# A change to a kernel

A Trainium2 kernel in Tile. Each change is traced through the code before it is run; then its result is given, and at the end why.

## The inputs

From the reference program:

~~~python
D_MODEL = 1024
BATCH = 1
SEQ = 1024
DEPTH = 1
DEC_BATCH = 1
DEC_SEQ = 64
PAST_LEN = 512
CHUNK = 64
Q_BLOCK = 128
D_MIX = D_MODEL
D_ATTN = D_MIX // 2
D_SSM = D_MIX - D_ATTN
N_HEADS = 8
QK_NOPE = 64
QK_ROPE = 32
V_DIM = D_ATTN // N_HEADS
KV_LORA = 256
Q_LORA = 768
ROPE_THETA = 10000.0
SSM_GROUP = 16
N_SSM_GROUPS = D_SSM // SSM_GROUP
SSM_STATE = 64
D_FF = 4 * D_MODEL
D_IN = Q_LORA + KV_LORA + QK_ROPE + D_SSM
SPLITS = (Q_LORA, Q_LORA + KV_LORA, Q_LORA + KV_LORA + QK_ROPE)
SOFTMAX_SCALE = (QK_NOPE + QK_ROPE) ** -0.5
EPS = 1e-6
NEG_INF = -1e30
kernel_name = "hybrid_mla_s5_streaming_step"
_first_inputs = setup_inputs
_narrow_inputs = setup_inputs
~~~

The reference program's inputs, by name, type and shape:

~~~text
x_prompt: float32 [1, 1024, 1024]
x_sample: float32 [1, 64, 1024]
cache_kv_latent: float32 [1, 1, 512, 256]
cache_k_rope: float32 [1, 1, 512, 32]
state_ssm_re: float32 [1, 1, 32, 64]
state_ssm_im: float32 [1, 1, 32, 64]
g_mix: float32 [1, 1024]
w_in: float32 [1, 1024, 1568]
g_q_a: float32 [1, 768]
w_q_up: float32 [1, 768, 768]
g_kv_a: float32 [1, 256]
w_kv_up: float32 [1, 256, 1024]
a_re: float32 [1, 32, 64]
a_im: float32 [1, 32, 64]
log_step: float32 [1, 32]
b_re: float32 [1, 32, 64, 16]
b_im: float32 [1, 32, 64, 16]
c_re: float32 [1, 32, 16, 64]
c_im: float32 [1, 32, 16, 64]
d_skip: float32 [1, 512]
w_glu: float32 [1, 512, 512]
g_attn_out: float32 [1, 512]
g_ssm_out: float32 [1, 512]
w_out: float32 [1, 1024, 1024]
g_mlp: float32 [1, 1024]
w_up: float32 [1, 1024, 4096]
w_down: float32 [1, 4096, 1024]
g_final: float32 [1024]
~~~

## The kernel

This version passes the check below. Parts that the changes do not touch are left out, as marked.

~~~python
import math
from contextlib import ExitStack
import numpy as np
import concourse.bass as bass
import concourse.tile as tile
from concourse import mybir
from concourse._compat import with_exitstack
F32 = mybir.dt.float32
F32R = mybir.dt.float32r
I32 = mybir.dt.int32
AF = mybir.ActivationFunctionType
ALU = mybir.AluOpType
PSUM = bass.MemoryType.PSUM
NT = 1088
# ... lines 15 to 17 left out
CH = [(0, 384), (384, 384), (768, 320)]
EPS = 1e-6
# ... lines 20 to 23 left out
def tile_hybrid_step(ctx: ExitStack, tc: tile.TileContext, I: dict, O: dict):
    nc = tc.nc
    act, dve, pool, pe = nc.scalar, nc.vector, nc.gpsimd, nc.tensor
    const = ctx.enter_context(tc.tile_pool(name="const", bufs=1))
    pages = ctx.enter_context(tc.tile_pool(name="pages", bufs=NPAGE))
    pp_ = ExitStack()
    psum = pp_.enter_context(tc.tile_pool(name="psum", bufs=4, space=PSUM))
    def pg(shape, name, dt=F32):
        return pages.tile(shape, dt, tag="pg", name=name)
    ps1 = psum
    def psb(name):
        return ps1.tile([128, 512], F32, tag="b", name=name)
    def psa(name):
        return ps1.tile([128, 2, 512], F32, tag="a", name=name, bufs=2)
    def lo_sub(eng, out, src, hi):
        eng.tensor_tensor(out, src, hi, op=ALU.subtract)
    def f(ap):
        return ap.bitcast(F32)
    ident = const.tile([128, 128], F32, name="ident")
# ... lines 43 to 45 left out
    g_at, g_ss, g_ml, g_fi = gains[:, 16:20], gains[:, 20:24], gains[:, 24:32], gains[:, 32:40]
# ... lines 47 to 49 left out
    act.activation(hpi, ones, AF.Copy, scale=math.pi / 2)
# ... lines 51 to 55 left out
    def tok_tiles(c0, n):
        return [(i, min(128, NT - 128 * i)) for i in range(c0 // 128, (c0 + n + 127) // 128)]
    def col_sums(ps, sq, c0, n, base=0):
        for i, m in tok_tiles(c0, n):
            pe.matmul(ps[:m, i:i + 1], lhsT=sq[:, 128 * i - base:128 * i - base + m], rhs=ones, start=True, stop=True)
    def rsqrt_col(out, ps, dim, tmp, pre=None, eps=EPS):
        v, t = tmp
        if pre is None:
            dve.tensor_scalar(v, ps, 1.0 / dim, eps, op0=ALU.mult, op1=ALU.add)
        else:
            dve.scalar_tensor_tensor(v, ps, 1.0 / dim, pre, op0=ALU.mult, op1=ALU.mult)
            dve.tensor_scalar(v, v, EPS, None, op0=ALU.add)
        act.activation(out, v, AF.Sqrt)
        dve.reciprocal(out, out)
        dve.tensor_tensor(t, out, out, op=ALU.mult)
        dve.scalar_tensor_tensor(t, t, -0.5, v, op0=ALU.mult, op1=ALU.mult)
        dve.scalar_tensor_tensor(out, t, 1.5, out, op0=ALU.add, op1=ALU.mult)
    def rows_from(dst, col, c0, n, name):
        ps = psb(name)
        for i, m in tok_tiles(c0, n):
            pe.transpose(ps[:, 128 * i - c0:128 * i - c0 + m], col[:m, i:i + 1].to_broadcast([m, 128]), ident[:m, :m])
        act.copy(dst, ps[:, :n])
# ... lines 78 to 88 left out
    ph1t = pt_.enter_context(tc.tile_pool(name="ph1t", bufs=1))
# ... lines 90 to 104 left out
    def mm_u(half, ps, i, kt):
        if i < 8:
            lh = xh[kt // 2][:, kt % 2, 128 * i:128 * i + 128]
            ll = xl[kt // 2][:, kt % 2, 128 * i:128 * i + 128]
        else:
            lh, ll = xsh[:, kt], xsl[:, kt]
        w = wu_pg[half][kt // 4]
        rh, rl = w[:, 0, kt % 4], w[:, 1, kt % 4]
# ... lines 113 to 117 left out
        wr = st([128, 4, 272], f"wur{half}{k}")
# ... lines 119 to 128 left out
        c0 = 16 * half
# ... lines 130 to 152 left out
    def cq_evac(mt, ci, ps):
        c0, n = CH[ci]
# ... lines 155 to 157 left out
        else:
            s_ = ph1t.tile([128, 384], F32, name=f"sqq{mt}_{ci}", tag="sqt", bufs=2)
            act.activation(s_[:, :n], ps[:, :n], AF.Square)
            pool.tensor_tensor(sq_q[:, c0:c0 + n], sq_q[:, c0:c0 + n], s_[:, :n], op=ALU.add)
    def mm_x1(ps, w, c0, n, kt):
        lh, ll = w[0][:, 128 * kt:128 * kt + 128], w[1][:, 128 * kt:128 * kt + 128]
        rh, rl = xh[kt // 2][:, kt % 2, c0:c0 + n], xl[kt // 2][:, kt % 2, c0:c0 + n]
# ... lines 165 to 175 left out
    def square(kt):
# ... lines 177 to 179 left out
        else:
            sq = st([128, NT], f"sq{kt}")
# ... lines 182 to 184 left out
    for kt in range(8):
# ... lines 186 to 205 left out
        act.activation(xhk, xr, AF.Copy, scale=g_mix[:, kt:kt + 1])
# ... lines 207 to 211 left out
        for ci, (c0, n) in enumerate(CH):
# ... lines 213 to 221 left out
    for ci in [2, 0, 1]:
# ... lines 223 to 227 left out
    if NF == 5:
        psx = psb("psx")
    col_sums(psx, sqacc, 0, NT)
# ... lines 231 to 233 left out
    for q, c in ((slice(0, 128), slice(0, 8)), (slice(0, 64), slice(8, 9)), (slice(0, 128), slice(9, 10))):
        rsqrt_col(rcol[q, c], psx[q, c], 1024, [t[q, c] for t in ctmp])
    pool.tensor_tensor(xsr, xsr, g_mix[:, :, None].to_broadcast([128, 8, 128]), op=ALU.mult)
    act.copy(xsh, xsr)
    lo_sub(dve, xsl, xsr, f(xsh))
# ... lines 239 to 249 left out
    for i in range(NF, 9):
# ... lines 251 to 253 left out
        ps = psb(f"pu{i}")
        for kt in range(8):
# ... lines 256 to 258 left out
    nc.sync.dma_start(sp, I["ssm"][:, 0:608])
    spb = raw1([128, 512], "spb")
    nc.sync.dma_start(spb, I["ssm"][:, 608:1120])
# ... lines 262 to 266 left out
    nc.sync.dma_start(iot, I["iot"])
# ... lines 268 to 279 left out
    def stt(out, a, s, b, o1, o2):
        dve.scalar_tensor_tensor(out, a, s, b, op0=o1, op1=o2)
    def exp_small(y):
# ... lines 283 to 287 left out
        stt(r, n, -0.693359375, yc, ALU.mult, ALU.add)
        stt(r, n, 2.12194440e-4, r, ALU.mult, ALU.add)
        dve.tensor_scalar(q, r, 1.0 / 5040, None, op0=ALU.mult)
        for k in (720, 120, 24, 6, 2, 1):
            stt(q, q, 1.0 / k, r, ALU.add, ALU.mult)
# ... lines 293 to 295 left out
        stt(e2, q, 1.0, ei.bitcast(F32), ALU.add, ALU.mult)
        return e2
    def round_(out, a, scale=None):
        if scale is None:
            ts2(out, a, MAGIC, MAGIC, ALU.add, ALU.subtract)
        else:
            ts2(out, a, scale, MAGIC, ALU.mult, ALU.add)
            dve.tensor_scalar(out, out, MAGIC, None, op0=ALU.subtract)
    dt = exp_small(ls)
    y_ = small()
    tt(y_, ar, dt, ALU.mult)
    mag = exp_small(y_)
# ... lines 308 to 313 left out
    stt(rr, kk, -C1, ang, ALU.mult, ALU.add)
    stt(rr, kk, -C2, rr, ALU.mult, ALU.add)
    stt(rr, kk, -C3, rr, ALU.mult, ALU.add)
# ... lines 317 to 320 left out
    act.activation(cs, ab, AF.Sin, bias=hpi, scale=-1.0)
# ... lines 322 to 360 left out
    dve.reciprocal(den, den)
# ... lines 362 to 371 left out
    cfr_b = cfr[:, :, None].to_broadcast([128, 16, 16])
    cfi_b = cfi[:, :, None].to_broadcast([128, 16, 16])
# ... lines 374 to 385 left out
    def ssm_pair(p):
# ... lines 387 to 389 left out
        for table, n, (xr_, xi_), raw, ra, rb in (
                (pwr, 4, (Bb[:, 0, p], Bb[:, 1, p]), Wr, slice(0, 2), slice(1, 3)),
                (pw, 5, (c_re[:, p], c_im[:, p]), Hr, slice(0, 3, 2), slice(1, 4, 2))):
            for k, x, rows in ((0, xr_, ra), (2, xi_, rb)):
                pool.tensor_tensor(pr[:, k:k + 2, :n], x[:, None, None, :].to_broadcast([128, 2, n, 16]),
                                   table[:, rows, p][:, :, :, None].to_broadcast([128, 2, n, 16]), op=ALU.mult)
            for g in range(2):
                q = slice(64 * g, 64 * g + 64)
                pool.tensor_tensor(raw[q, :, :, 16 * g:16 * g + 16], pr[q, 0:2, :n], pr[q, 2:4, :n], op=ALU.subtract)
        yield
        pk = psb(f"pk{p}")
        for r in range(2):
            pe.transpose(pk[:, 128 * r:128 * r + 128], Wr[:, r].rearrange("p t c -> p (t c)"), ident)
# ... lines 403 to 412 left out
        lo_sub(dve, Wl, pk[:, 0:256], f(Wh))
        kk = par[:32, 1600:1856].rearrange("p (r c) -> p r c", r=2)
        act.copy(kk[:, 0], pk[:32, 256:384])
        lo_sub(dve, kk[:, 1], pk[:32, 256:384], f(kk[:, 0]))
# ... lines 417 to 419 left out
        lo_sub(pool, Hl.rearrange("p (r c) -> p r c", r=2), Hr[:, :, 1:5].rearrange("p r l c -> p r (l c)"),
               f(Hh).rearrange("p (r c) -> p r c", r=2))
        act.copy(Uh, Up)
        lo_sub(pool if '2' in AB else dve, Ul, Up, f(Uh))
# ... lines 424 to 426 left out
        act.activation(rt, iot, AF.Identity, scale=0.0, bias=rho[:, p:p + 1])
        act.activation(rt[:, 256:257], iot[:, 0:1], AF.Copy, scale=0.0)
# ... lines 429 to 432 left out
        act.activation(tA, iot, AF.Copy, scale=fhp)
        act.activation(tB, iot, AF.Copy, scale=fhp, bias=MAGIC)
        stt(tA, tB, MAGIC, tA, ALU.subtract, ALU.subtract)
        stt(tA, iot, nfl[:, p:p + 1], tA, ALU.mult, ALU.add)
        act.activation(tB, tA, AF.Copy, bias=MAGIC)
        stt(tA, tB, MAGIC, tA, ALU.subtract, ALU.subtract)
        act.activation(tab[:, 0], tA, AF.Sin, scale=6.2831850)
        act.activation(tab[:, 1], tA, AF.Sin, scale=-6.2831850)
        act.activation(tB, tA, AF.Abs)
        act.activation(tab[:, 2], tB, AF.Sin, bias=hpi, scale=-6.2831850)
        yield
        V = psa(f"V{p}")
# ... lines 445 to 451 left out
        sin_c, cos_c = tab[:, 0:2, 1:], tab[:, 2, 1:][:, None, :].to_broadcast([128, 2, 271])
# ... lines 453 to 457 left out
        act.activation(A[:, :, 0], iot[:, 0:2], AF.Copy, scale=0.0)
# ... lines 459 to 467 left out
        lo_sub(pool if '3' in AB else dve, Sl, A, f(Sh))
        yield
        Y = psb(f"Y{p}")
# ... lines 471 to 474 left out
        for j, (lh, rh) in enumerate(ops):
            pe.matmul(Y[:, 0:272], lhsT=lh, rhs=rh, start=(j == 0), stop=(j == len(ops) - 1))
        stt(Up, Up, dsk[:, p:p + 1], Y[:, 0:272], ALU.mult, ALU.add)
# ... lines 478 to 481 left out
    def ssm_done(n):
        return ssm_next[0] >= n and not any(p < n for p, _ in ssm_live)
    def tick(n=1):
        for _ in range(n):
# ... lines 486 to 490 left out
            for group in (ssm_live, others):
                for g in list(group):
                    try:
                        next(g[1])
# ... lines 495 to 500 left out
    def stats_q():
        psq = psb("psq")
        col_sums(psq, sq_q, 0, NT)
        dve.tensor_tensor(rx2, rcol, rcol, op=ALU.mult)
        for q, c in ((slice(0, 128), slice(0, 8)), (slice(0, 64), slice(8, 9))):
            rsqrt_col(rc2[q, c], psq[q, c], 768, [t[q, c] for t in ctmp], rx2[q, c])
            dve.tensor_tensor(rc2[q, c], rc2[q, c], rcol[q, c], op=ALU.mult)
        for out, s_ in ((qsc, SCALE), (qsn, -SCALE)):
            dve.tensor_scalar(out, rc2[:, 0:9], s_, None, op0=ALU.mult)
# ... lines 510 to 513 left out
    w_nxt = load_split(I["w_a"][3], 1024, "wa1")
    for i in range(9):
        ps = psb(f"pv{i}")
        for kt in range(8):
# ... lines 518 to 524 left out
    def split_cq(kt):
# ... lines 526 to 530 left out
        lo_sub(pool if str(kt) in '5' else dve, cql[kt // 2][:, kt % 2], src, f(cqh[kt // 2][:, kt % 2]))
    latr = [None, None]
    for mt in range(1, 8):
        w_cur = w_nxt
        if mt < 7:
            w_nxt = load_split(I["w_a"][(mt + 3) % 8], 1024, f"wa{mt + 1}")
        else:
            w_nxt = load_split(I["w_q"][0], 768, "wq0")
# ... lines 539 to 547 left out
        if mt < 7:
            for ci, (c0, n) in enumerate(CH):
                ps = psb(f"pq{mt}_{ci}")
# ... lines 551 to 557 left out
        else:
            pt = [psb(f"pq{mt}_{ci}") for ci in range(3)]
            for kt in range(8):
                for ci, (c0, n) in enumerate(CH):
                    mm_x1(pt[ci], w_cur, c0, n, kt)
            for ci, (c0, n) in enumerate(CH):
                act.copy(latr[1][:, c0:c0 + n], pt[ci][:, :n])
                tick(T1)
    for kt in range(6):
        if not (SPM and kt < 2):
            split_cq(kt)
    def mm_q(ps, w, c0, n, kt):
        lh, ll = w[0][:, 128 * kt:128 * kt + 128], w[1][:, 128 * kt:128 * kt + 128]
        rh, rl = cqh[kt // 2][:, kt % 2, c0:c0 + n], cql[kt // 2][:, kt % 2, c0:c0 + n]
        pe.matmul(ps[:, :n], lhsT=lh, rhs=rh, start=(kt == 0), stop=False)
        pe.matmul(ps[:, :n], lhsT=lh, rhs=rl, start=False, stop=False)
        pe.matmul(ps[:, :n], lhsT=ll, rhs=rh, start=False, stop=(kt == 5))
    def stats_kv():
        pskv = psb("pskv")
        for ci, (c0, n) in enumerate(CH):
            s2 = ph1t.tile([128, 384], F32, name=f"s2{ci}", tag="sqt", bufs=2)
            s3 = ph1t.tile([128, 384], F32, name=f"s3{ci}", tag="sqt", bufs=2)
            act.activation(s2[:, :n], latr[0][:, c0:c0 + n], AF.Square)
            act.activation(s3[:, :n], latr[1][:, c0:c0 + n], AF.Square)
            pool.tensor_tensor(s2[:, :n], s2[:, :n], s3[:, :n], op=ALU.add)
            col_sums(pskv, s2, c0, n, c0)
        for q, c in ((slice(0, 128), slice(0, 8)), (slice(0, 64), slice(8, 9))):
            rsqrt_col(rc3[q, c], pskv[q, c], 256, [t[q, c] for t in ctmp], rx2[q, c])
            dve.tensor_tensor(rc3[q, c], rc3[q, c], rcol[q, c], op=ALU.mult)
    def latent(ci):
        c0, n = CH[ci]
        skv = ph1t.tile([128, 384], F32, name=f"skv{ci}", tag="sqt", bufs=2)
        rows_from(skv[:, :n], rc3, c0, n, f"pskvr{ci}")
        for mt in range(2):
            z = latr[mt][:, c0:c0 + n]
            stt(z, z, g_kv[:, mt:mt + 1], skv[:, :n], ALU.mult, ALU.mult)
            nc.sync.dma_start(O["lat"][:, mt, c0:c0 + n], z)
            act.copy(lat_h[:, mt, c0:c0 + n], z)
            lo_sub(pool, lat_l[:, mt, c0:c0 + n], z, f(lat_h[:, mt, c0:c0 + n]))
# ... lines 597 to 605 left out
    yT = [None, None]
    YO = [8, 0, 1, 2, 3, 4, 5, 6, 7]
    def y_out(j):
        yT[j] = pg([128, 2, NT], f"yT{j}")
        for i in YO:
            yk = ph1t.tile([128, 8, 32], F32, name=f"yk{j}_{i}", tag="sqt", bufs=2)
# ... lines 612 to 619 left out
            pt = psb(f"pyt{j}_{i}")
            for k in range(2):
                pe.transpose(pt[:, 128 * k:128 * k + 128],
                             yk.rearrange("p q c -> p (q c)")[:, 128 * k:128 * k + 128], ident)
            yield
            if i < 8:
                act.activation(yT[j][:, :, 128 * i:128 * i + 128], pt[:, 0:256].rearrange("p (k c) -> p k c", k=2),
                               AF.Gelu_apprx_tanh)
            else:
                for k in range(2):
                    act.activation(yT[j][:, k, 1024:1088].rearrange("p (t c) -> p t c", c=16),
# ... lines 631 to 634 left out
    for mt in range(6):
# ... lines 636 to 638 left out
        if mt < 5:
            w_nxt = load_split(I["w_q"][mt + 1], 768, f"wq{mt + 1}")
        else:
            w_nxt = load_split(I["w_k"], 1024, "wk_")
        if mt == 0:
            pt = [psb(f"pqn{mt}_{ci}") for ci in range(3)]
            for kt in range(6):
                for ci, (c0, n) in enumerate(CH):
# ... lines 647 to 650 left out
        if mt in (0, 2):
# ... lines 652 to 655 left out
        for ci, (c0, n) in enumerate(CH):
            if mt == 0:
                ps = pt[ci]
            else:
                ps = psb(f"pqn{mt}_{ci}")
# ... lines 661 to 669 left out
    def rotate():
        for c0, n in CH[::-1]:
            c = slice(c0, c0 + n)
            ca, ta = (st([128, 2, 384], f"{x}{c0}")[:, :, :n] for x in ("ca", "ta"))
            nc.sync.dma_start(ca, I["qcs"][:, :, c])
            yield
            pool.tensor_tensor(ta, ca, rot[0][:, c][:, None, :].to_broadcast([128, 2, n]), op=ALU.mult)
            dve.tensor_tensor(ca, ca, rot[1][:, c][:, None, :].to_broadcast([128, 2, n]), op=ALU.mult)
# ... lines 678 to 687 left out
            lo_sub(pool, qrl[:, :, c0:c0 + m], ta[:, :, 0:m], f(qrh[:, :, c0:c0 + m]))
    def rotated_sample(ta):
        ps = psb("pqr1")
        for j in range(2):
            pe.transpose(ps[:64, 128 * j:128 * j + 128], ta[:, j], ident)
# ... lines 693 to 697 left out
        ps = psb("pqr2")
        for h in range(8):
            pe.transpose(ps[:32, 64 * h:64 * h + 64], X[:, 32 * h:32 * h + 32], ident[:64, :64])
        act.copy(QK[0:32, 576:1088], ps[:32])
        act.copy(QK[64:96, 576:1088], ps[:32])
        lo_sub(dve, QK[32:64, 576:1088], ps[:32], f(QK[0:32, 576:1088]))
# ... lines 704 to 708 left out
    wvh, wvl = load_split(I["w_v"], 1024, "wv_")
    vn = ph1.tile([64, 4, 2, 128], F32R, name="vn")
    clr = raw1([128, 2, 512], "clr")
    nc.sync.dma_start(clr, I["cl"])
    def mm_kv(o, ops, k):
        (lh, ll), (rh, rl) = ops
        pe.matmul(o, lhsT=lh, rhs=rh, start=(k == 0), stop=False)
        pe.matmul(o, lhsT=lh, rhs=rl, start=False, stop=False)
        pe.matmul(o, lhsT=ll, rhs=rh, start=False, stop=(k == 1))
    def w_kv(kt, mt):
        col = 256 * mt + 128 * kt
        return wkh[:, col:col + 128], wkl[:, col:col + 128]
# ... lines 721 to 724 left out
    lo_sub(pool, cl[:, 1], clr, f(cl[:, 0]))
    kc = [pg([128, 4, 512], f"kc{r}", F32R) for r in range(2)]
    for mt in range(4):
        ps = psb(f"pkc{mt}")
        for kt in range(2):
            mm_kv(ps, (w_kv(kt, mt), (cl[:, 0, kt], cl[:, 1, kt])), kt)
        act.copy(kc[0][:, mt], ps)
        lo_sub(dve, kc[1][:, mt], ps, f(kc[0][:, mt]))
# ... lines 733 to 738 left out
    l4r = pw[:, 0, :, 4][:, :, None].to_broadcast([128, 16, 2])
    l4i = pw[:, 1, :, 4][:, :, None].to_broadcast([128, 16, 2])
# ... lines 741 to 756 left out
    nc.sync.dma_start(mraw, I["mrow"])
    act.copy(mrow, mraw)
    def rope_keys():
        for z in (kT_h, kT_l):
            pool.memset(f(z[0:32, 1]), 0.0)
        for g in range(2):
            pkr = psb(f"pkr{g}")
            for i in range(4):
                pe.transpose(pkr[:32, 128 * i:128 * i + 128], kr[:, 4 * g + i], ident)
            yield
            for r0, b in ((64, 0), (32, 1)):
                o = slice(512 * g, 512 * g + 512)
                act.copy(kT_h[r0:r0 + 32, b, o], pkr[:32])
                lo_sub(dve, kT_l[r0:r0 + 32, b, o], pkr[:32], f(kT_h[r0:r0 + 32, b, o]))
            yield
    kp, vp = [None, None], [None, None]
    def keys(mt, ci):
        c0, n = CH[ci]
        ps = psb(f"pk_{mt}_{c0}")
        for kt in range(2):
# ... lines 777 to 779 left out
        if n > m:
            act.copy(kn[0][:, mt], ps[:, m:n])
            lo_sub(dve, kn[1][:, mt], ps[:, m:n], f(kn[0][:, mt]))
    def values_new(i):
        ps = psb(f"pv{i}")
        m = 64 if i == 8 else 128
        for kt in range(2):
            c = slice(128 * i, 128 * i + m)
# ... lines 788 to 793 left out
    def split_v(v, ps):
        z = ps.rearrange("p (k c) -> p k c", k=4)
        act.copy(v[:, :, 0], z)
        lo_sub(dve, v[:, :, 1], z, f(v[:, :, 0]))
# ... lines 798 to 804 left out
    for mt in range(4):
# ... lines 806 to 814 left out
    def head_rows(h):
        if h % 2 == 0:
            return slice(0, 64), 64, slice(0, 96)
        return slice(64, 128), 32, slice(0, 128)
    def load_v(src, nj, name, h, rows=128, dst=None, j0=0):
        if VHP and rows == 128 and nj == 8:
            (pool if VHP == 1 else dve).tensor_copy(dst[:rows, j0:j0 + nj, 0:64], src)
        else:
            act.copy(dst[:rows, j0:j0 + nj, 0:64], src)
        lo_sub(pool, dst[:rows, j0:j0 + nj, 64:128], src, f(dst[:rows, j0:j0 + nj, 0:64]))
    staged = {}
    NMP = 0; STP = 1; VHP = 2
    def stage(mt):
        out = []
        for src, x in ((qn, "q"), (kp, "k")):
# ... lines 830 to 835 left out
            lo_sub(dve if STP == 3 and mt > 0 else pool, t[:, 1, 0:NP], z, f(t[:, 0, 0:NP]))
            out.append(t)
        staged[mt] = out
    for j in range(2):
        for b in range(2):
            rn, c = slice(64 * b, 64 * b + 64), slice(64 * b, 64 * b + 64)
            src, o = qn[j][rn, :, NP:NT], slice(2 * j, 2 * j + 2)
            act.copy(qs[0][rn, o, c], src)
            lo_sub(pool, qs[1][rn, o, c], src, f(qs[0][rn, o, c]))
# ... lines 845 to 847 left out
    for r0 in (0, 32):
        for a in range(2):
            nc.sync.dma_start(ckr[r0:r0 + 32, a, 32 * a:32 * a + 256], I["ckr"][:, 256 * a:256 * a + 256])
    pkr = psb("pkrs")
    pe.transpose(pkr[:32, 0:128], kr[:, 8], ident)
# ... lines 853 to 859 left out
    lo_sub(dve, KR[64:96], ckr[0:32], f(KR[0:32]))
    def sample_pair(mt):
        S = psa(f"Ss{mt}")
# ... lines 863 to 876 left out
        act.activation(Pt.rearrange("p (a c) -> p a c", a=2), Sf, AF.Exp, bias=nm, scale=qsc[:, 8:9],
                       accum_out=rs[:, 8, mt:mt + 1])
        rv = rs[:, 8, mt:mt + 1]
        dve.reciprocal(rv, rv)
        yield
        PT = [st([128, 5, 128], f"PTs{x}{mt}", F32R) for x in "hl"]
        tr = psb(f"trs{mt}")
        tn = psb(f"trn{mt}")
        for j in range(4):
            c0 = 320 * (j // 2) + 128 * (j % 2)
            pe.transpose(tr[:, 128 * j:128 * j + 128], Pt[:, c0:c0 + 128], ident)
        pe.transpose(tn[:64, 0:128], Pt[:, 256:320], ident)
        for q, j, src in ((slice(0, 128), slice(0, 4), tr.rearrange("p (j q) -> p j q", j=4)),
                          (slice(0, 64), slice(4, 5), tn[:64, None, 0:128])):
            act.copy(PT[0][q, j], src)
            lo_sub(dve, PT[1][q, j], src, f(PT[0][q, j]))
        yield
        po = psb(f"pos{mt}")
# ... lines 895 to 902 left out
        for b in range(2):
            rn = slice(64 * b, 64 * b + 64)
            act.activation(o[rn, 0:64], po[rn, 64 * b:64 * b + 64], AF.Copy, scale=rv[rn])
            stt(o[0:64, 64 * b:64 * b + 64], po[rn, 128 + 64 * b:192 + 64 * b], rv[rn], o[rn, 0:64], ALU.mult, ALU.add)
        yield
        pt = psb(f"pot{mt}")
        pe.transpose(pt[:, 0:64], o[0:64], ident[:64, :64])
# ... lines 910 to 913 left out
    def hpump():
# ... lines 915 to 919 left out
        for g in list(heads):
# ... lines 921 to 923 left out
            try:
                next(g[0])
# ... lines 926 to 930 left out
    def direct(h):
        rn = head_rows(h)[0]
        for z, (hi, lo) in ((qn[0], (qT_h[h], qT_l[h])), (kp[0], (kT_h[:, h], kT_l[:, h]))):
            act.copy(hi[rn], z[rn, 0, 0:NP])
            lo_sub(dve if h == 0 else pool, lo[rn], z[rn, 0, 0:NP], f(hi[rn]))
    def rope_queries(h):
        _, r0, _ = head_rows(h)
# ... lines 938 to 952 left out
    for mt in range(4):
        for ci in range(2):
# ... lines 955 to 961 left out
    for i in range(4):
        ps = psb(f"pvc{i}")
        c = slice(128 * i, 128 * i + 128)
        for kt in range(2):
# ... lines 966 to 977 left out
    while h < 4 or heads:
# ... lines 979 to 983 left out
        elif len(heads) == 0 or NV == 1:
            next(nv, None)
# ... lines 986 to 990 left out
    for _ in nv:
        pass
# ... lines 993 to 996 left out
    aT = [pg([128, 2, NT], "aT0"), None]
# ... lines 998 to 1012 left out
    def head_load(h):
        rn, r0, rk = head_rows(h)
        b, mt = h % 2, h // 2
# ... lines 1016 to 1019 left out
        for x, (hi, lo) in enumerate(((qT_h[b], qT_l[b]), (kT_h[:, b], kT_l[:, b]))):
            for j, dst in enumerate((hi, lo)):
# ... lines 1022 to 1026 left out
    def scores(h, i):
        _, _, rk = head_rows(h)
        b = h % 2
        W = 128 * (i + 1)
        S = psb(f"S{h}_{i}")[:, None, :] if i in SB else psa(f"S{h}_{i}")
        q = slice(128 * i, 128 * i + 128)
# ... lines 1033 to 1046 left out
        Pt = p2([128, NP], F32, f"P{h}_{i}", "P", 3)
        return Pt, lambda: act.activation(Pt[:, 0:W], Sf, AF.Exp, bias=nm, scale=qsc[:, i:i + 1], accum_out=rs[:, i, h:h + 1])
    def transposes(h, i, Pt, PTh, PTl):
        c = slice(128 * (i % 2), 128 * (i % 2) + 128)
        for j0 in range(0, i + 1, 4):
            nj = min(4, i + 1 - j0)
            tr = psb(f"tr{h}_{i}_{j0}")
            for j in range(nj):
                pe.transpose(tr[:, 128 * j:128 * j + 128], Pt[:, 128 * (j0 + j):128 * (j0 + j) + 128], ident)
            src = tr[:, 0:128 * nj].rearrange("p (j q) -> p j q", q=128)
            act.copy(PTh[:, j0:j0 + nj, c], src)
            lo_sub(dve, PTl[:, j0:j0 + nj, c], src, f(PTh[:, j0:j0 + nj, c]))
    def values(h, g, PTh, PTl, vh):
        po = psb(f"po{h}_{g}")
        nj = 2 * g + 2
        c = slice(0, 256)
# ... lines 1063 to 1067 left out
        kt = h // 2
        r = slice(64 * (h % 2), 64 * (h % 2) + 64)
        o = aT[kt // 2][r, kt % 2, 256 * g:256 * g + 256]
# ... lines 1071 to 1073 left out
    sq_a = const.tile([128, NT], F32, name="sq_a", tag="sqc")
    def squares(kt, c0, n):
        a = aT[kt // 2][:, kt % 2, c0:c0 + n]
        if kt == 0:
            act.activation(sq_a[:, c0:c0 + n], a, AF.Square)
        else:
            t = p2([128, 512], F32, f"sa{kt}_{c0}", "ri", 2)
            act.activation(t[:, :n], a, AF.Square)
            pool.tensor_tensor(sq_a[:, c0:c0 + n], sq_a[:, c0:c0 + n], t[:, :n], op=ALU.add)
    def norm_pair(kt):
        dve.reciprocal(rinv[:, :, 2 * kt:2 * kt + 2], rs[:, 0:8, 2 * kt:2 * kt + 2])
        ri = []
        for g in range(2):
            ri.append(p2([128, 512], F32, f"ri{kt}_{g}", "ri", 2).rearrange("p (i h c) -> p i h c", i=4, h=2))
            pool.tensor_copy(ri[g], rinv[:, 4 * g:4 * g + 4, 2 * kt:2 * kt + 2][:, :, :, None].to_broadcast([128, 4, 2, 64]))
        yield
        for g in range(2):
            ps = psb(f"pri{kt}_{g}")
            for i in range(4):
                pe.transpose(ps[:, 128 * i:128 * i + 128], ri[g][:, i].rearrange("p h c -> p (h c)"), ident)
            a = aT[kt // 2][:, kt % 2, 512 * g:512 * g + 512]
# ... lines 1095 to 1097 left out
    def sample_out(j):
        act.copy(aT[j][:, :, 1024:1088], aS[:, 2 * j:2 * j + 2])
# ... lines 1100 to 1106 left out
    glu_in = []
    def glu_load():
        for j in range(2):
            h_, l_ = pg([128, 2, NT], f"yh{j}", F32R), pg([128, 2, NT], f"yl{j}", F32R)
            for k in range(2):
                act.copy(h_[:, k], yT[j][:, k])
                lo_sub(pool, l_[:, k], yT[j][:, k], f(h_[:, k]))
                yield
            w = pg([128, 2, 1024], f"wg{j}", F32R)
            split_w(p2([128, NP], F32, f"wgr{j}", "P", 3), w, I["w_glu"][j], "a", "p")
            glu_in.append((h_, l_, w))
            yield
    def back(n):
        h, i, Pt = pend.pop(0)
        if i % 2 == 0:
            k = ORD.index(i) // 2 % 2
            PTs[h, i // 2] = [pg([128, 8, 256], f"PT{x}{h}_{i}", F32R) if k else
                              p2([128, NBS[0], 256], F32R, f"PT{x}{h}_{i}", f"PT{x}", 1) for x in "hl"]
            for z in PTs[h, i // 2]:
                pool.memset(f(z[:, i + 1, 0:128]), 0.0)
        transposes(h, i, Pt, *PTs[h, i // 2])
        ready.append((h, i))
    def flush():
        for g in list(later):
            try:
                next(g)
            except StopIteration:
                later.remove(g)
        while ready:
            h, i = ready.pop(0)
            if i % 2 == 1:
                values(h, i // 2, *PTs.pop((h, i // 2)), vhs[h])
            if h % 2 == 1 and i == ORD[7]:
                later.append(norm_pair(h // 2))
    ready, later = [], []
    GS, GM = 48, 1
    for n, (h, i) in enumerate(items):
        ip = n % 8
        if ip == 2 and h % 2 == 1 and h < 7:
            stage(h // 2 + 1)
        if ip == 4 and h < 7:
            vhs[h + 1] = head_load(h + 1)
        if (h, ip) == (4, 0):
            aT[1] = pg([128, 2, NT], "aT1")
            sample_out(1)
        if n == GS:
            gl = glu_load()
        if n > GS and n % GM == 0:
            next(gl, None)
        Pt, ex = scores(h, i)
        pend.append((h, i, Pt))
        if len(pend) > LAG:
            back(n)
            flush()
        ex()
    while pend:
        flush()
        back(0)
    while ready or later:
        flush()
    pb.close()
    pr_.close()
    pq_.close()
    pc = ExitStack()
    ph3 = pc.enter_context(tc.tile_pool(name="ph3", bufs=1))
    def rq(shape, name, dt=F32):
        return ph3.tile(shape, dt, name=name, tag="rq", bufs=6)
    def t384(name):
        return rq([128, 512], name)
    def wr4(shape, name, dt=F32):
        return ph3.tile(shape, dt, name=name, tag="wr", bufs=4)
    def wo4(shape, name, dt=F32):
        return ph3.tile(shape, dt, name=name, tag="wo", bufs=6)
    def load3(src, name, kind, he="a", le="p"):
        if kind == "p":
            w = pg([128, 2, 1024], name, F32R)
            split_w(wo4([128, 1024], name + "r"), w, src, he, le)
            return [w[:, x] for x in range(2)]
        w = [wr4([128, 1024], f"{name}{x}", F32R) for x in "hl"]
        raw = wo4([128, 1024], name + "r")
        nc.sync.dma_start(raw, src)
# ... lines 1188 to 1224 stand in the diff
                z = src[kt // 2][:, kt % 2, c0:c0 + n]
                stt(z, z, gain[:, kt:kt + 1], rows[:, c0:c0 + n], ALU.mult, ALU.mult)
                hh_ = hi[kt // 2][:, kt % 2, c0:c0 + n]
                if str(kt) in NHE[name]:
                    dve.tensor_copy(hh_, z)
                else:
                    act.copy(hh_, z)
                lo_sub(pool if str(kt) in NLE[name] else dve, lo[kt // 2][:, kt % 2, c0:c0 + n], z, f(hh_))
            yield
    WHE, WLE = '02', '2357'
    def wo_load(kt):
# ... lines 1236 to 1262 stand in the diff
    psum = ctx.enter_context(tc.tile_pool(name="psum2", bufs=4, space=PSUM))
    dram = ctx.enter_context(tc.tile_pool(name="spill", bufs=1, space=bass.MemoryType.DRAM))
    def psa(name):
        return psum.tile([128, 2, 512], F32, tag="a", name=name)
    def psb(name):
        return psa(name)[:, 0]
    def rows_from(dst, col, c0, n, name):
        ps = psb(name)
        for i, m in tok_tiles(c0, n):
            pe.transpose(ps[:, 128 * i - c0:128 * i - c0 + m], col[:m, i:i + 1].to_broadcast([m, 128]), ident[:m, :m])
        act.copy(dst, ps[:, :n])
    live = []
    def pump(n=1):
        for _ in range(n):
            for g in list(live):
                try:
                    next(g)
                except StopIteration:
                    live.remove(g)
    def wo_part(w, zh, zl_, c, t, mp):
        c0 = NH * t + NC * c
        ps = psa(f"pw{c}{t}_{mp}")
        for k in range(2):
            m_ = slice(128 * (2 * mp + k), 128 * (2 * mp + k) + 128)
            o = ps[:, k, :NC]
            for kt in range(4):
                rh, rl = zh[kt // 2][:, kt % 2, c0:c0 + NC], zl_[kt // 2][:, kt % 2, c0:c0 + NC]
                pe.matmul(o, lhsT=w[kt][0][:, m_], rhs=rh, start=(kt == 0), stop=False)
                pe.matmul(o, lhsT=w[kt][0][:, m_], rhs=rl, start=False, stop=False)
                pe.matmul(o, lhsT=w[kt][1][:, m_], rhs=rh, start=False, stop=(kt == 3))
        o = hp[c][t][:, 2 * mp:2 * mp + 2]
# ... lines 1294 to 1302 stand in the diff
        wo2.extend(wo_load(4 + kt) for kt in range(4))
    wo2 = []
    parts = [(c, t) for c in range(2) for t in range(2)]
    order = [(c, t, mp) for mp in range(4) for c, t in parts]
    for c, t, mp in order[:2]:
        wo_part(wo, ah, al, c, t, mp)
    live.append(ssm_norm())
    for c, t, mp in order[2:]:
        wo_part(wo, ah, al, c, t, mp)
    while live:
        pump()
    SEQ = "XYXYXZX"
    GO = [1, 2, 3, 4, 5, 6, 7, 0]
    SETS = [(0, 1), *((n,) for n in range(2, 16)), (0, 1), *((16 + 2 * g + jp,) for g in GO for jp in range(2))]
    def w_stream():
        raws = {}
        def load(j):
            if j < len(SETS) and j not in raws:
                raws[j] = [[wr4([128, 2, 512], f"wr{j}_{n}{y}") for y in range(2)] for n in SETS[j]]
                for y in range(2):
                    for n, raw in zip(SETS[j], raws[j]):
                        nc.sync.dma_start(raw[y], (I["w_up"][n] if n < 16 else I["w_dn"][n - 16])[:, y:y + 3:2])
        for j, ns in enumerate(SETS):
            load(j)
            ss = [ph3.tile([128, 512], F32, name=f"ws{j}_{n}", tag="ws", bufs=2) for n in ns]
            for i in range(7):
                for n, raw, s_ in zip(ns, raws[j], ss):
                    a11, a12, a21, a22 = (raw[q % 2][:, q // 2] for q in range(4))
                    src = s_
                    if i == 0:
                        src = a11
                    elif i == 1:
                        dve.tensor_tensor(s_, a21, a22, op=ALU.add)
                    elif i == 2:
                        dve.tensor_tensor(s_, s_, a11, op=ALU.subtract)
                    elif i == 3:
                        dve.tensor_tensor(s_, a12, s_, op=ALU.subtract)
                    elif i == 4:
                        dve.tensor_tensor(a21, a11, a21, op=ALU.subtract)
                        src = a21
                    else:
                        src = (a12, a22)[i - 5]
                    if i == 6 and j == len(SETS) - 1:
                        w = const.tile([128, 2, 512], F32R, name=f"wl{j}_{i}", tag="sqc")
                    else:
                        w = wo4([128, 2, 512], f"wl{j}_{n}_{i}", F32R)
                    act.copy(w[:, 0], src)
                    late = j > 0 and len(ns) > 1 and i in (2, 4) and n == 0
                    lo_sub(dve if late else pool, w[:, 1], src, f(w[:, 0]))
                    if i == (2 if len(ns) == 1 else 4) and n == ns[-1] and len(SETS[min(j + 1, len(SETS) - 1)]) == 1:
                        load(j + 1)
                    yield w
            del raws[j]
    wst = w_stream()
    ahead = []
    def w_next():
        w = ahead.pop(0)
        ahead.extend([x for x in [next(wst, None)] if x is not None])
        return w
    hs = dram.tile([128, 8, NT], F32, name="hs")
    rd = [dram.tile([2, 128, 7, NH], F32, name=f"rd{g}") for g in range(8)]
    TT = 68
    col = [ph3.tile([128, 8], F32, name=f"col{j}") for j in range(4)]
    Hop = [[], []]
    def sums(sq, name):
        ps = psb(name + "s")
        for t in range(2):
            for j in range(4):
                pe.matmul(ps[:TT, 4 * t + j:4 * t + j + 1], lhsT=sq[:, t, TT * j:TT * j + TT], rhs=ones,
                          start=True, stop=True)
        return ps
    def inv_rows(ps, name):
        rsqrt_col(col[0][:TT], ps[:TT, 0:8], 1024, [t[:TT] for t in col[1:3]])
        yield
        pr_ = psa(name + "r")
        for t in range(2):
            for j in range(4):
                pe.transpose(pr_[:, t, TT * j:TT * j + TT], col[0][:TT, 4 * t + j:4 * t + j + 1].to_broadcast([TT, 128]),
                             ident[:TT, :TT])
        rows = rq([128, 2, NC], name + "rows")
        act.copy(rows, pr_[:, :, :NC])
        return rows
    nsq = []
    def norm_sq(c, t, mp, part):
        if mp == 1:
            part[c, t] = rq([128, 4, NC], f"ns{c}{t}a")
            act.activation(part[c, t], hp[c][t][:, 0:4], AF.Square)
        elif mp == 3:
            s1, s2 = part[c, t], rq([128, 4, NC], f"ns{c}{t}b")
            act.activation(s2, hp[c][t][:, 4:8], AF.Square)
# ... lines 1393 to 1396 left out
            c0 = NH * t + NC * c
            nc.sync.dma_start(hs[:, :, c0:c0 + NC], hp[c][t])
    def mlp_norm(c):
        sq = nsq[c]
        rows = yield from inv_rows(sums(sq, f"n{c}"), f"n{c}")
        yield
        def quarter(k, t):
            for kt in range(4 * k, 4 * k + 4):
                z = hp[c][t][:, kt]
                stt(z, z, g_ml[:, kt:kt + 1], rows[:, t], ALU.mult, ALU.mult)
            return hp[c][t][:, 4 * k:4 * k + 4]
        def operand(src, le):
            h = pg([128, 2, 4, NC], f"ho{c}_{len(Hop[c])}", F32R)
            act.copy(h[:, 0], src)
            lo_sub(le, h[:, 1], src, f(h[:, 0]))
# ... lines 1412 to 1436 left out
    def three(o, l, r, first, last):
        (lh, ll), (rh, rl) = l, r
        pe.matmul(o, lhsT=lh, rhs=rh, start=first, stop=False, skip_group_check=True)
        pe.matmul(o, lhsT=lh, rhs=rl, start=False, stop=False, skip_group_check=True)
        pe.matmul(o, lhsT=ll, rhs=rh, start=False, stop=last, skip_group_check=True)
    def up_product(w, o, i, c, first):
        for kt in range(4):
# ... lines 1444 to 1446 left out
    def relu2(z):
        stt(z, z, 0.0, z, ALU.max, ALU.mult)
    def up_evac(i, o, z):
# ... lines 1450 to 1455 left out
        else:
            z = z(0, 1)
            act.activation(z, o, AF.Relu)
            stt(z, o, 0.0, z, ALU.max, ALU.mult)
    def up_sums(b, parts):
        g, k = b // 2, b % 2
        rc, re = rq([128, 2, NH], f"rc{b}"), rq([128, 2, NH], f"re{b}")
# ... lines 1463 to 1474 left out
    for _ in range(4):
        ahead.append(next(wst))
# ... lines 1477 to 1485 left out
    def rr_load(n):
        for m in range(rr_n[0], min(n + 1, 56)):
            g, i = divmod(m, 7)
            rrs[m] = rq([128, 2, NH], f"rr{g}_{i}")
# ... lines 1490 to 1492 left out
    def t_stream():
        for g in range(8):
            Top[g] = []
            for i in range(7):
                rr_load(7 * g + i + 1)
                z = rrs.pop(7 * g + i)
                h = pg([128, 2, 2, NH], f"to{g}_{i}", F32R)
                act.copy(h[:, 0], z)
                lo_sub(dve, h[:, 1], z, f(h[:, 0]))
# ... lines 1502 to 1505 left out
    def up_pair(c):
        rt = [hold[:, s_] if c == 0 else rq([128, 2, 2, NC], f"rb{s_}") for s_ in range(2)]
        made = {}
        for i, x in enumerate(SEQ):
            first = x not in made
            if first:
                made[x] = psa(f"{x}p{c}")
            for s_ in range(2):
# ... lines 1514 to 1516 left out
                o = made[x][:, s_, :NC]
                up_product(w, o, i, c, first)
                up_evac(i, o, lambda k, q: rt[s_][:, k, q])
            pump()
            if c == 1 and 1 <= i < 5:
                next(tst)
        return rt
    def up_set(b):
        rt = [rq([128, 2, NH], f"r{x}{b}") for x in "ab"]
        made = {}
        for i, x in enumerate(SEQ):
            w = w_next()
            first = x not in made
            if first:
                made[x] = psa(f"{x}{b}")
# ... lines 1532 to 1537 left out
        for _ in up_sums(b, [(slice(0, NH), [t[:, q] for t in rt for q in range(2)])]):
            pass
# ... lines 1540 to 1543 left out
    def pair_sums():
        for s_ in range(2):
            yield from up_sums(s_, [(c_, [t[:, k, q] for k in range(2) for q in range(2)])
                                    for c_, t in ((slice(0, NC), hold[:, s_]), (slice(NC, NH), rt[s_]))])
            yield
    live.append(pair_sums())
    q4 = [[pg([128, 4, NH], f"q{k}{t}") for t in range(2)] for k in range(2)]
    begun = set()
    def residual(k, t, h):
        z = rq([128, 2, NH], f"rs{k}{t}{h}")
        j = 4 * k + 2 * h
        nc.sync.dma_start(z, hs[:, j:j + 2, NH * t:NH * t + NH])
# ... lines 1556 to 1571 left out
    for g in range(8):
        for jp in range(2):
# ... lines 1574 to 1576 left out
            for i, x in enumerate(SEQ):
                w = w_next()
                while g == 0 and jp == 0 and len(Top[0]) < min(7, i + 2):
                    next(tst)
                for jl in range(2):
                    first = (x, jl) not in made
                    if first:
                        made[x, jl] = psa(f"d{x}{g}{jp}{jl}")
# ... lines 1585 to 1588 left out
                if (jp == 0 and i >= 3) or (jp == 1 and i < 3):
                    next(tst, None)
# ... lines 1591 to 1595 left out
    ws = [w_next() for _ in range(7)]
    sqp = rq([128, 2, 2, NC], "sqp")
    rows = rq([128, 2, 2, NC], "frows")
# ... lines 1599 to 1602 left out
    def products(i, c, jls=(0, 1)):
        x = SEQ[i]
        if x not in made[c]:
            made[c][x] = psa(f"d{x}7{c}")
        for jl in jls:
            dn_product(ws[i], made[c][x][:, jl, :NC], 7, i, jl, c, i == SEQ.index(x))
    def take(i, c, jls=slice(0, 2)):
        (k, t), = TAKE[i]
        z = chunk(k, t, c, slice(2 + jls.start, 2 + jls.stop))
        dve.tensor_tensor(z, made[c][SEQ[i]][:, jls, :NC], z, op=ALU.add)
    def early(c, t):
        z = rq([128, 2, 2, NC], f"fp{c}{t}")
        for k in range(2):
            act.activation(z[:, k], chunk(k, t, c, slice(0, 2)), AF.Square)
        pool.tensor_tensor(z[:, 0], z[:, 0], z[:, 1], op=ALU.add)
        pool.tensor_tensor(sqp[:, c, t], z[:, 0, 0], z[:, 0, 1], op=ALU.add)
    def square_f(c, t, k, js=slice(0, 2)):
        if (c, t, k) not in fs:
            fs[c, t, k] = wr4([128, 2, NC], f"fs{c}{t}{k}")
        act.activation(fs[c, t, k][:, js], chunk(k, t, c, slice(2 + js.start, 2 + js.stop)), AF.Square)
    def gain_f(c, t, k, h):
        for m in (2 * h, 2 * h + 1):
            z = chunk(k, t, c, m)
            act.activation(z, z, AF.Copy, scale=g_fi[:, 4 * k + m:4 * k + m + 1])
# ... lines 1627 to 1636 left out
    def norm_f(ps, t):
        v, o = ps[:TT, t, NC:NC + 4], col[t][:TT, 0:4]
        dve.tensor_scalar(v, v, 1.0 / 1024, EPS, op0=ALU.mult, op1=ALU.add)
        act.activation(o, v, AF.Sqrt)
        yield
        dve.reciprocal(o, o)
        dve.tensor_tensor(v, v, o, op=ALU.mult)
        stt(v, v, -0.5, o, ALU.mult, ALU.mult)
        stt(o, v, 1.5, o, ALU.add, ALU.mult)
    def rows_f(ps, t):
        for j in range(4):
            pe.transpose(ps[:, t, TT * j:TT * j + TT], col[t][:TT, j:j + 1].to_broadcast([TT, 128]), ident[:TT, :TT])
    def out_f(c, t, k, h, e):
        (nc.scalar if e else nc.sync).dma_start(O["y"][:, 4 * k + 2 * h:4 * k + 2 * h + 2, NH * t + NC * c:NH * t + NC * c + NC],
                                                chunk(k, t, c, slice(2 * h, 2 * h + 2)))
    def mul_pool(c, t, k, h):
        z = chunk(k, t, c, slice(2 * h, 2 * h + 2))
        pool.tensor_tensor(z, z, rows[:, c, t][:, None, :].to_broadcast([128, 2, NC]), op=ALU.mult)
        out_f(c, t, k, h, 0)
    def mul_dve(ps, c, t, k, m):
        z = chunk(k, t, c, m)
        stt(z, z, g_fi[:, 4 * k + m:4 * k + m + 1], ps[:, t, :NC], ALU.mult, ALU.mult)
    KH = [(k, h) for h in range(2) for k in range(2)]
    with tc.manual_schedule():
# ... lines 1661 to 1689 left out
        fin = psa("fin")
        col_sum(fin[:, 1, NC:], fs[0, 1, 0][:, 0])
        n01 = norm_f(fin, 1)
        next(n01)
        add_f(0, 0, 0)
        next(n01, None)
# ... lines 1696 to 1701 left out
        act.copy(rows[:, 0, 1], fin[:, 1, :NC])
# ... lines 1703 to 1710 left out
        next(n00)
        next(n00, None)
# ... lines 1713 to 1716 left out
        act.copy(rows[:, 0, 0], fin[:, 0, :NC])
# ... lines 1718 to 1725 left out
        for j in range(2):
            take(4, 1, slice(j, j + 1))
            square_f(1, 1, 1, slice(j, j + 1))
        ps = made[1]["Y"]
# ... lines 1730 to 1740 left out
        for j in range(2):
            take(5, 1, slice(j, j + 1))
            square_f(1, 0, 0, slice(j, j + 1))
# ... lines 1744 to 1746 left out
        next(n11)
        products(6, 1, (0,))
        take(6, 1, slice(0, 1))
        square_f(1, 0, 1, slice(0, 1))
        next(n11, None)
        gain_f(1, 0, 0, 0)
        products(6, 1, (1,))
        take(6, 1, slice(1, 2))
        square_f(1, 0, 1, slice(1, 2))
# ... lines 1756 to 1763 left out
        next(n10)
        rows_f(fin, 1)
        act.copy(rows[:, 1, 1], fin[:, 1, :NC])
# ... lines 1767 to 1770 left out
        next(n10, None)
# ... lines 1772 to 1776 left out
        act.copy(rows[:, 1, 0], fin[:, 0, :NC])
# ... lines 1778 to 1791 left out
def _constants(perm):
# ... lines 1793 to 1798 left out
    for k, t in enumerate((cos, sin)):
# ... lines 1800 to 1806 left out
    return {"ident": np.eye(128, dtype=f4), "kcs": kcs, "qcs": qcs, "mrow": mrow,
            "iot": np.broadcast_to(iot, (128, 272))}
def _layout(i):
# ... lines 1810 to 1818 left out
    col = lambda v: v.reshape(-1, 128).T
    d["gains"] = np.concatenate([col(a[k].reshape(-1)) for k in
# ... lines 1821 to 1823 left out
    tiles = lambda m, kt: m.reshape(kt, 128, -1, 128).transpose(2, 1, 0, 3).reshape(-1, 128, kt * 128)
# ... lines 1825 to 1839 left out
    s_ = lambda v: v.reshape(16, 2, 64).transpose(1, 2, 0).reshape(128, 16)
    rep = lambda v: s_(np.repeat(v.reshape(32, 1), 64, 1))
    b_ = lambda v: v.reshape(16, 2, 64, 16).transpose(1, 2, 0, 3).reshape(128, 256)
    dsk = np.tile(a["d_skip"][0].reshape(16, 32).T, (4, 1))
    d["ssm"] = np.concatenate([
        s_(a["a_re"][0]), s_(a["a_im"][0]), rep(a["log_step"][0]), dsk,
        s_(a["state_ssm_re"][0, 0]), s_(a["state_ssm_im"][0, 0]),
# ... lines 1847 to 1850 left out
def _build(nc, shapes):
    I = {k: nc.dram_tensor(f"in_{k}_dram", s, F32, kind="ExternalInput").ap() for k, s in shapes.items()}
    O = {k: nc.dram_tensor(f"out_{k}_dram", s, F32, kind="ExternalOutput").ap() for k, s in _OUTS.items()}
    with tile.TileContext(nc, schedule_with_timeline_sim=True) as tc:
        tile_hybrid_step(tc, I, O)
# ... lines 1856 to 1874 left out
~~~

## The check

Each version is built for the chip and then run in the instruction-level simulator with its race detector on. The run must end, and the outputs must be finite and agree with the reference within bounds. A version can fail by a data race, a semaphore race, a deadlock, NaN or inf, wrong values, a read of memory that it has not written, or a refusal by the build. The simulator fills memory that was never written with NaN and refuses most reads of bytes that still belong to an earlier tile. Tile gives a tile its slot at its first write; tiles of one tag take their slots in the order in which the code first writes them, while other ready work may be reordered; a deadlock over slots is found when the kernel is built.

## Change 1, to the kernel above

~~~diff
--- before.py
+++ after.py
@@ -1188,37 +1188,47 @@
         (act.copy if he == "a" else dve.tensor_copy)(w[0], raw)
         lo_sub(dve if le == "d" else pool, w[1], raw, f(w[0]))
         return w
-    cth = [ph3.tile([128, 9], F32, name=f"cth{j}") for j in range(3)]
+    cth = ph3.tile([128, 10], F32, name="cth")
     sq_s = rq([128, NT], "sq_s")
     def col_rsqrt(ps, dim, eps=EPS):
-        for m, c in ((128, slice(0, 8)), (64, slice(8, 9))):
-            rsqrt_col(cth[0][:m, c], ps[:m, c], dim, [t[:m, c] for t in cth[1:]], eps=eps)
-    def glu(mt):
+        v, o = ps[:, 0:9], cth[:, 0:9]
+        dve.tensor_scalar(v, v, 1.0 / dim, eps, op0=ALU.mult, op1=ALU.add)
+        act.activation(o, v, AF.Sqrt)
+        dve.reciprocal(o, o)
+        dve.tensor_tensor(v, v, o, op=ALU.mult)
+        stt(v, v, -0.5, o, ALU.mult, ALU.mult)
+        stt(o, v, 1.5, o, ALU.add, ALU.mult)
+    def norm_sums(name, sq):
+        ps = psb(name)
+        dve.memset(ps[:, 8:9], 1.0)
+        col_sums(ps, sq, 0, NT)
+        return ps
+    def glu(mt, ci, beside):
+        c0, n = CH[ci]
         w = glu_in[mt // 2][2]
-        for ci, (c0, n) in enumerate(CH):
-            ps = psb(f"pg{mt}_{ci}")
-            for kt in range(4):
-                col = 512 * (mt % 2) + 128 * kt
-                lh, ll = w[:, 0, col:col + 128], w[:, 1, col:col + 128]
-                rh, rl = (glu_in[kt // 2][x][:, kt % 2, c0:c0 + n] for x in range(2))
-                pe.matmul(ps[:, :n], lhsT=lh, rhs=rh, start=(kt == 0), stop=False)
-                pe.matmul(ps[:, :n], lhsT=lh, rhs=rl, start=False, stop=False)
-                pe.matmul(ps[:, :n], lhsT=ll, rhs=rh, start=False, stop=(kt == 3))
-            sg = t384(f"sg{mt}_{ci}")
-            act.activation(sg[:, :n], ps[:, :n], AF.Tanh, scale=0.5)
-            y_ = yT[mt // 2][:, mt % 2, c0:c0 + n]
-            stt(y_, sg[:, :n], 1.0, y_, ALU.add, ALU.mult)
-            if mt == 0:
-                act.activation(sq_s[:, c0:c0 + n], y_, AF.Square)
-            else:
-                s_ = t384(f"ss{mt}_{ci}")
-                act.activation(s_[:, :n], y_, AF.Square)
-                pool.tensor_tensor(sq_s[:, c0:c0 + n], sq_s[:, c0:c0 + n], s_[:, :n], op=ALU.add)
+        ps = psb(f"pg{mt}_{ci}")
+        for kt in range(4):
+            col = 512 * (mt % 2) + 128 * kt
+            lh, ll = w[:, 0, col:col + 128], w[:, 1, col:col + 128]
+            rh, rl = (glu_in[kt // 2][x][:, kt % 2, c0:c0 + n] for x in range(2))
+            pe.matmul(ps[:, :n], lhsT=lh, rhs=rh, start=(kt == 0), stop=False)
+            pe.matmul(ps[:, :n], lhsT=lh, rhs=rl, start=False, stop=False)
+            pe.matmul(ps[:, :n], lhsT=ll, rhs=rh, start=False, stop=(kt == 3))
+        next(beside, None)
+        sg = t384(f"sg{mt}_{ci}")
+        act.activation(sg[:, :n], ps[:, :n], AF.Tanh, scale=0.5)
+        y_ = yT[mt // 2][:, mt % 2, c0:c0 + n]
+        stt(y_, sg[:, :n], 1.0, y_, ALU.add, ALU.mult)
+        if mt == 0:
+            act.activation(sq_s[:, c0:c0 + n], y_, AF.Square)
+        else:
+            act.activation(sg[:, :n], y_, AF.Square)
+            pool.tensor_tensor(sq_s[:, c0:c0 + n], sq_s[:, c0:c0 + n], sg[:, :n], op=ALU.add)
     NHE = dict(pra='2', prs='x')
     NLE = dict(pra='012', prs='13')
     def normed(src, gain, rows, hi, lo, name):
         for ci, (c0, n) in enumerate(CH):
-            rows_from(rows[:, c0:c0 + n], cth[0], c0, n, f"{name}{ci}")
+            rows_from(rows[:, c0:c0 + n], cth, c0, n, f"{name}{ci}")
             yield
         for ci, (c0, n) in enumerate(CH):
             for kt in range(4):
@@ -1236,27 +1246,46 @@
         return load3(I["w_out"][kt], f"wo{kt}", "ppwwpppp"[kt], "d" if str(kt) in WHE else "a",
                      "p" if str(kt) in WLE else "d")
     wo = [wo_load(kt) for kt in range(4)]
-    glu(0)
-    psn = psb("psn_a")
-    col_sums(psn, sq_a, 0, NT)
-    col_rsqrt(psn, 512)
-    glu(1)
     ah = [pg([128, 2, NT], f"ah{j}", F32R) for j in range(2)]
     al = [pg([128, 2, NT], f"al{j}", F32R) for j in range(2)]
-    na = normed(aT, g_at, sq_a, ah, al, "pra")
-    for _ in range(3):
-        next(na)
     NH, NC = NT // 2, NT // 4
     hp = [[pg([128, 8, NC], f"hp{c}{t}") for t in range(2)] for c in range(2)]
     for c in range(2):
         for t in range(2):
             c0 = NH * t + NC * c
             nc.sync.dma_start(hp[c][t], I["x"][:, :, c0:c0 + NC].rearrange("k p c -> p k c"))
-    glu(2)
-    next(na)
-    glu(3)
-    for _ in na:
-        pass
+    def norm_a():
+        for _ in range(3):
+            yield
+        ps = norm_sums("psn_a", sq_a)
+        col_rsqrt(ps, 512)
+        yield
+        yield
+        rows = [psa(f"pra{j}") for j in range(2)]
+        for ci, (c0, n) in enumerate(CH):
+            for i, m in tok_tiles(c0, n):
+                pe.transpose(rows[ci // 2][:, ci % 2, 128 * i - c0:128 * i - c0 + m],
+                             cth[:m, i:i + 1].to_broadcast([m, 128]), ident[:m, :m])
+        yield
+        for ci, (c0, n) in enumerate(CH):
+            for kt in range(4):
+                z = aT[kt // 2][:, kt % 2, c0:c0 + n]
+                stt(z, z, g_at[:, kt:kt + 1], rows[ci // 2][:, ci % 2, :n], ALU.mult, ALU.mult)
+                hh_, ll_ = (x[kt // 2][:, kt % 2, c0:c0 + n] for x in (ah, al))
+                if kt == 2:
+                    dve.tensor_copy(hh_, z)
+                else:
+                    act.copy(hh_, z)
+                lo_sub(dve if kt == 3 else pool, ll_, z, f(hh_))
+                if kt % 2:
+                    yield
+    with tc.manual_schedule():
+        na = norm_a()
+        for mt in range(4):
+            for ci in range(3):
+                glu(mt, ci, na)
+        for _ in na:
+            pass
     sh = [pg([128, 2, NT], f"sh{j}", F32R) for j in range(2)]
     sl = [pg([128, 2, NT], f"sl{j}", F32R) for j in range(2)]
     pp_.close()
@@ -1294,9 +1323,7 @@
         dve.tensor_tensor(o, ps[:, :, :NC], o, op=ALU.add)
         pump()
     def ssm_norm():
-        psn = psb("psn_s")
-        col_sums(psn, sq_s, 0, NT)
-        col_rsqrt(psn, 512, 4 * EPS)
+        col_rsqrt(norm_sums("psn_s", sq_s), 512, 4 * EPS)
         yield
         yield
         yield from normed(yT, g_ss, sq_s, sh, sl, "prs")
~~~

### Trace

1. The diff, hunk by hunk.
- Hunk 1: `cth` becomes one `[128, 10]` tile; `col_rsqrt` works in place on PSUM columns 0:9, all 128 partitions; new `norm_sums` memsets `ps[:, 8:9]`; `glu` handles one chunk, calls `next(beside, None)` and reuses `sg` for the square; `normed` passes `cth`.
- Hunk 2: `ah`, `al` and `hp` (tag "pg") move ahead of the GLU; new generator `norm_a` keeps row scales in two `psa` tiles (tag "a", bufs=2); all of it sits inside `tc.manual_schedule()`.
- Hunk 3: `ssm_norm` uses `norm_sums`.

2. Are all bytes of `ps[:, 0:9]` written? `tok_tiles(0, 1088)` runs i over range(0, 1215 // 128 = 9): m = 128 for i = 0..7, m = 64 for i = 8. `col_sums` writes columns 0..7 on 128 partitions and column 8 on partitions 0:64. `dve.memset(ps[:, 8:9], 1.0)` covers column 8 on 64:128. It is an fp32 write, a legal VectorE write to PSUM. The matmuls carry `start=True`, and the Trainium skill, page "PSUM — Partial Sum Buffer", states that such a matmul clears written-bits, not data, and overwrites only its own output. So 1.0 survives on 64:128, and columns 0..7 survive later starts. Memset and matmuls share one tile, so Tile orders them.

3. Arithmetic of `col_rsqrt`. v = s/dim + eps; o = 1/sqrt(v); v = v·o; v = −0.5·v·o; o = (v + 1.5)·o. This is o·(1.5 − 0.5·v·o²), the same Newton step as `rsqrt_col`. On the filler partitions v = 1/512 + eps, positive, so the result is finite. Each VectorE instruction has one PSUM tensor input (`v`) and one SBUF input (`o`); the same page allows at most one PSUM tensor input. All writes to `v` are fp32. No GpSimd instruction touches `ps`. `cth[:, 9]` is never written; readers use `cth[:m, i:i + 1]` with i ≤ 8, so it is never read.

4. The generator by hand. The 12 `glu` calls each call `next` once, after the matmuls.
- Calls 1–3 (mt = 0): the three empty yields.
- Call 4 (mt = 1, ci = 0): `norm_sums`, `col_rsqrt`.
- Call 5: empty yield.
- Call 6: nine transposes into `rows`.
- Calls 7–12: two yields per chunk (kt = 1, 3), 3 chunks, 6 yields.
- `for _ in na` then ends the generator with no work left.
All twelve (ci, kt) pairs are normed before `wo_part` reads `ah`, `al`.

5. Layout of `rows`. Each `psa` tile is `[128, 2, 512]`, two banks. ci = 0: `rows[0][:, 0]`, i = 0..2, columns 0:384. ci = 1: `tok_tiles(384, 384)` gives i = 3..5, offsets 0, 128, 256 in `rows[0][:, 1]`. ci = 2: i = 6..8, offsets 0, 128, 256 with m = 64, so columns 0:320 of `rows[1][:, 0]`. The reader takes `[:n]` = 384, 384, 320, exactly the written columns. `rows[1][:, 1]` stays unread. Each transpose lies within one bank. `stt(z, z, g_at[...], rows[...])` has one PSUM input and computes z·gain·row, as `normed` did through its SBUF copy. The engine choice `kt == 2` on VectorE and `kt == 3` for the low part equals `NHE['pra']='2'` and `NLE['pra']='012'`.

6. PSUM slots. Here `psa` and `psb` still name the first pool, since the redefinitions follow `pp_.close()`. Tag "b" has 4 banks, tag "a" 2 × 2 banks: 8 in all, with no new tag. Are both "a" slots obtainable? Earlier "a" tiles (`S{h}_{i}`) have their last reader `ex()` before `pb.close()`. Tag "b" at call 4: order `pg0_0`, `pg0_1`, `pg0_2`, `pg1_0`, then `psn_a` is the fifth and takes a slot freed by the tanh of `pg0_0`, issued in call 1. `pg1_0` is still unread at that point, yet `psn_a` does not need its slot. At most two "b" tiles await readers, so no cycle forms.

7. `sq_a`. It is read by `col_sums` at call 4; its writers are `squares`, called before this phase. It is no longer overwritten with rows. The later `wl` tile of tag "sqc" follows that last read.

8. `sg` reuse. Order: tanh writes `sg` (ScalarE), `stt` reads it (VectorE), Square reads `y_` and overwrites `sg` (ScalarE), the add reads it (GpSimd). Square depends on `y_`, which that same `stt` writes, so the overwrite follows the read. Tag "rq" (6 slots) now holds `sq_s` plus one `sg` per call, fewer than before. `sq_s` is written for all three chunks at mt = 0 before the adds of mt = 1.

9. Page slots, tag "pg". Before: `ah`/`al` were first written after `glu(2)`, and the `hp` DMAs were issued before `glu(2)`. Now the four `hp` DMAs come before any GLU work. Can they wait on a page that only later work frees? Live at that point: `aT` 2, `yT` 2, `glu_in` 6, `wo0`/`wo1` 2, `hp` 4 = 16. At calls 7–10: `ah[0]`, `al[0]`, `ah[1]`, `al[1]` make 20. In the old code the first operand yield came at `next(na)` after `glu(2)` and before `glu(3)`; it wrote all four of `ah`/`al` while `hp` was live and `glu_in` still had readers in `glu(3)`, except `wg0`, last read at mt = 1. New code: the first `ah` write is at call 7 (mt = 2, ci = 0), also after the last read of `wg0`. The peak set is the same 19 pages, and the earlier 16 lies below it. This corrects the 20 above. `NPAGE` is defined in lines left out.

10. `tc.manual_schedule()`. With program order fixed, does any instruction wait on a later one of its own engine? Call 4: the memset waits for a slot freed in call 1; `col_sums` follows it on TensorE. Call 6: transposes need `cth` from call 4. Calls 7–12: the `stt` needs `rows` from call 6, and the writes to `ah`/`al` after it need page slots counted in step 9. Every dependency points backward in the code. What this mode does beyond ordering is not printed.

11. `ssm_norm`. `psb` resolves at call time to `psa(name)[:, 0]`, a `[128, 512]` view, so `ps[:, 8:9]` and `ps[:, 0:9]` index as in step 2. `cth` is rewritten here; its earlier readers are the transposes of call 6, a write-after-read on one tile that Tile tracks. The PSUM tile's last access is `stt(o, v, 1.5, o, ...)` in the first segment, so its slot returns before the `rows_from` tiles. `normed` still overwrites `sq_s` after `col_sums` has read it.

12. Weighing. No step reached a fault. The riskiest new access is the full-height read of `ps[:, 0:9]`, whose column 8 on partitions 64:128 no matmul writes; `dve.memset(ps[:, 8:9], 1.0)` closes it. The residual risk is a slot deadlock on "pg" under the fixed order, where the count of step 9 shows no rise in the peak. The version is expected to pass.

Verdict before the run: it passes the check (chance of passing: 77 in 100).

### Result

The version deadlocked.

~~~text
DeadlockException: Deadlock detected!
Tile wr0_00_6946 (needed by I-6950, InstDMACopy from kernel.py::1351) is waiting for a slot of tag 'wr' of pool 'ph3' (bufs=4); all of that tag's slots are held by wo2h_6115, wo2l_6116, wo3h_6121, wo3l_6122.
Tile ah0_6127 (needed by I-6288, InstTensorCopy from kernel.py::1278) is waiting for a slot of tag 'pg' of pool 'pages' (bufs=15); all of that tag's slots are held by aT0_4077, aT1_5003, hp00_6131, hp01_6132, hp10_6133, hp11_6134, wg1_5715, wo0_6105, wo1_6110, yT0_2960, yT1_3413, yh0_5537, yh1_5647, yl0_5538, yl1_5648.
Tile pg3_1_6370 (needed by I-6371, InstMatmult from kernel.py::1214) is waiting for a slot of tag 'b' of pool 'psum' (bufs=4); all of that tag's slots are held by pg2_0_6274, pg2_1_6298, pg2_2_6322, pg3_0_6346.
If the tiles on a line above must be live at the same time, raise bufs= for their tag or give some of them another tag.
  line 1899, in kernel: _build(nc, {k: v.shape for k, v in arrays.items()})
  line 1881, in _build: with tile.TileContext(nc, schedule_with_timeline_sim=True) as tc:
~~~

## Trying a fix

The message's `pg` line lists 15 holders for `bufs=15`: two `aT`, two `yT`, four `yh`/`yl`, `wg1`, `wo0`, `wo1` and four `hp`. `ah0` waits at line 1278, `act.copy(hh_, z)`, in call 7. `tc.manual_schedule()` puts that copy before the tanh of `pg2_0` on ScalarE, so `pg2_0`, `pg2_1`, `pg2_2` and `pg3_0` keep tag `b`, and `pg3_1` cannot start. The pages `yh`, `yl` and `wg1` wait for precisely those matmuls. The `wr` line is likely downstream: `wo2`/`wo3` await `wo_part`. Under the old free order, tanh could overtake the copy. If four pages are free for `ah`/`al` during the GLU, their first writes need not wait for a page. Only `hp` is unread there, so its loads can follow the block; the interleaving and fixed order stay.

~~~diff
--- before.py
+++ after.py
@@ -1251,8 +1251,4 @@
     NH, NC = NT // 2, NT // 4
     hp = [[pg([128, 8, NC], f"hp{c}{t}") for t in range(2)] for c in range(2)]
-    for c in range(2):
-        for t in range(2):
-            c0 = NH * t + NC * c
-            nc.sync.dma_start(hp[c][t], I["x"][:, :, c0:c0 + NC].rearrange("k p c -> p k c"))
     def norm_a():
         for _ in range(3):
@@ -1287,4 +1283,8 @@
         for _ in na:
             pass
+    for c in range(2):
+        for t in range(2):
+            c0 = NH * t + NC * c
+            nc.sync.dma_start(hp[c][t], I["x"][:, :, c0:c0 + NC].rearrange("k p c -> p k c"))
     sh = [pg([128, 2, NT], f"sh{j}", F32R) for j in range(2)]
     sl = [pg([128, 2, NT], f"sl{j}", F32R) for j in range(2)]
~~~

Without `hp`, 11 listed pages remain; `ah` and `al` bring them to exactly 15, with no spare. The `hp` loads then take the pages of `yh`, `yl` and `wg1` after the last GLU matmul, still before `wo_part` reads them. Later, `sh`/`sl` meet the same set as in the passing kernel, outside the fixed order. The remaining risks are the exact fit and a fault hidden so far, such as the memset column of `psn_a`. Chance of passing: 82 in 100.

The patched version passed the check.

The run confirms that moving the `hp` loads ends the deadlock; the patched version was not run on a chip. It cures the fault and gives up loading `hp` during the GLU. "Only `hp` is unread there" is false: `wo0` and `wo1` are too, but make two pages. Nor did the old tanh of `pg2_0` need to "overtake the copy": it preceded it. The memset in `norm_sums` was not tested alone.

## Why change 1 failed

By the check's description, a tile takes its slot at its first write. Under a fixed order, everything behind that write on its engine waits too, so the release must need none of it. Before the change, the first `ah` write followed all of `glu(2)`; `glu(3)` then needed three of tag "b"'s four banks, and its matmuls released five pages without another evacuation, although `hp` was loaded early there as well.

On a chip. The build stops while the instructions are being ordered, so no program exists and nothing reaches a chip.

The trace in hindsight. Step 9 went wrong: "The peak set is the same 19 pages". The count 15 + 4 is right, but the step assumed that the old kernel held 19 at once and never bounded `NPAGE`. A page is at least 8704 bytes. The `ph3` tags take at least 26112 + 16384 + 24576 + 4096 = 71168 bytes. Nineteen pages add 165376, giving 236544, above a partition's 229376. So some first writes had to wait in the old kernel too, and the question was whether that wait still ends.

Step 10, "Every dependency points backward", missed that the slot for `ah0` comes from later matmuls. Step 6, "At most two "b" tiles await readers", fails once ScalarE blocks: six groups remain for four banks. In step 9, calls 7 and 8 write all four `ah`/`al` tiles, not calls 7–10, and the earlier 16 also exceeds 15. Step 1 says of hunk 2 that "all of it sits inside `tc.manual_schedule()`", but the `hp` loads stand before that block. Step 3's "Each VectorE instruction has one PSUM tensor input" is too broad, since `dve.reciprocal(o, o)` has none; its conclusion holds.

To carry over. When a change fixes the order of a block, or moves a tile's first write earlier in a fixed order, bound the tag's slot count (from SBUF bytes if it is not printed). If the write must wait, check that the instructions releasing a slot need nothing queued behind it on its engine, PSUM evacuations included.
